# A change to a kernel

A Trainium2 kernel in raw Bass. Each change is traced through the code before it is run; then its result is given, and at the end why.

## The inputs

From the reference program:

~~~python
D_MODEL = 1024
BATCH = 1
SEQ = 1024
DEPTH = 1
DEC_BATCH = 1
DEC_SEQ = 2048
PAST_LEN = 128
N_META = 16
GRID_W = 64
Q_BLOCK = 128
ROPE_THETA = 10000.0
NORM_EPS = 1e-6
GQA_HEADS = 8
GQA_KV_HEADS = 2
GQA_HEAD_DIM = 64
GQA_WIDTH = GQA_HEADS * GQA_HEAD_DIM
MLA_HEADS = 8
MLA_Q_RANK = 256
MLA_KV_RANK = 128
MLA_NOPE_DIM = 64
MLA_ROPE_DIM = 32
MLA_V_DIM = 64
MLA_QK_DIM = MLA_NOPE_DIM + MLA_ROPE_DIM
MLA_WIDTH = MLA_HEADS * MLA_V_DIM
D_MIX = GQA_WIDTH + MLA_WIDTH
IN_SPLITS = (GQA_HEADS * GQA_HEAD_DIM,
             GQA_KV_HEADS * GQA_HEAD_DIM,
             GQA_KV_HEADS * GQA_HEAD_DIM,
             MLA_Q_RANK,
             MLA_KV_RANK,
             MLA_ROPE_DIM)
D_IN = 512 + 128 + 128 + 256 + 128 + 32
IN_SPLIT_POINTS = (512, 640, 768, 1024, 1152)
N_GROUPS = 4
EXPERTS_PER_GROUP = 8
N_EXPERTS = N_GROUPS * EXPERTS_PER_GROUP
TOP_K = 2
D_EXPERT = 256
MOE_BLOCK = 128
kernel_name = "hymba_gqa_mla_hier_moe_encoder"
~~~

The reference program's inputs, by name, type and shape:

~~~text
x_prompt: float32 [1, 1024, 1024]
x_sample: float32 [1, 2048, 1024]
meta_tokens: float32 [16, 1024]
norm_mix_g: float32 [1, 1024]
w_in: float32 [1, 1024, 1184]
gqa_q_norm_g: float32 [1, 64]
gqa_k_norm_g: float32 [1, 64]
mla_q_norm_g: float32 [1, 256]
mla_kv_norm_g: float32 [1, 128]
w_mla_q_up: float32 [1, 256, 768]
w_mla_kv_up: float32 [1, 128, 1024]
gqa_out_norm_g: float32 [1, 512]
mla_out_norm_g: float32 [1, 512]
w_out: float32 [1, 1024, 1024]
norm_ffn_g: float32 [1, 1024]
w_router_group: float32 [1, 1024, 4]
b_router_group: float32 [1, 4]
w_router_expert: float32 [1, 1024, 32]
b_router_expert: float32 [1, 32]
w_expert_gate: float32 [1, 32, 1024, 256]
w_expert_up: float32 [1, 32, 1024, 256]
w_expert_down: float32 [1, 32, 256, 1024]
norm_final_g: float32 [1024]
~~~

## The kernel

This version passes the check below. Parts that the changes do not touch are left out, as marked.

~~~python
import numpy as np
import concourse.bass as bass
from concourse import mybir
from contextlib import ExitStack
F32 = mybir.dt.float32
F32R = mybir.dt.float32r
I32 = mybir.dt.int32
U32 = mybir.dt.uint32
ALU = mybir.AluOpType
ACT = mybir.ActivationFunctionType
AX = mybir.AxisListType
P = 128
D = 1024
KC = D // P
SEQ, DEC_SEQ, META = 1024, 2048, 16
TOK = SEQ + DEC_SEQ
KEYS = TOK + META
TILES = TOK // P
SUP = 4
W = SUP * P
EPS = 1e-6
GH, GKV, GD = 8, 2, 64
MH, QR, KVR, ND, RD, VD = 8, 256, 128, 64, 32, 64
# ... lines 24 to 33 left out
VC = VD + 1
# ... lines 35 to 38 left out
assert (2 * TOK + E * (P - 1)) // P < BLOCKS
STORED_M = 16 * (3 + 7 * TILES // 2)
def stage_project(nc, t, stored_m):
# ... lines 42 to 45 left out
    with ExitStack() as ctx:
        def sb(name, shape, dt=F32):
            return ctx.enter_context(nc.sbuf_tensor("a_" + name, shape, dt))
        def ps(name, shape):
            return ctx.enter_context(nc.psum_tensor("a_" + name, shape, F32))
        def sem(name):
            return ctx.enter_context(nc.semaphore("a_" + name))
# ... lines 53 to 56 left out
        w_vup = sb("w_vup", [P, MH * VD])
        ident = sb("ident", [P, P])
# ... lines 59 to 92 left out
        stage = sb("stage", [P, sum(n for _, n in SIZES)])
        assert KC * D_PAD <= sum(n for _, n in SIZES)
        at = {}
# ... lines 96 to 125 left out
        carrier, pool_carrier = sem("carrier"), sem("pool_carrier")
# ... lines 127 to 129 left out
        def count(units, kinds):
            return sum(kind in kinds for kind, _ in units)
# ... lines 132 to 154 left out
        def _(sp):
# ... lines 156 to 163 left out
            def store_t(B, b):
                meta = B is None
                c = slice(P, P + META) if meta else slice(0, BW)
                n = META if meta else BW
                kc = bass.ds(0, META) if meta else bass.ds(B * BW + META, BW)
# ... lines 169 to 178 left out
                if meta:
                    out += [(t["V"][kc, g], vst_g[0:META, b, 1, :, :].rearrange("p h c -> p (h c)"))]
# ... lines 181 to 186 left out
                assert len(out) == (META_T if meta else STORES_T)
                for o, i in out:
                    sp.dma_start(o, i).then_inc(stored_t[b], 16)
            def store_m(B):
                meta = B is None
                c = slice(P, P + META) if meta else slice(0, BW)
                kc = bass.ds(0, META) if meta else bass.ds(B * BW + META, BW)
# ... lines 194 to 196 left out
                if meta:
                    out += [(t["V"][kc, g], vst_m[0:META, 1, :, :].rearrange("p h c -> p (h c)"))]
# ... lines 199 to 204 left out
                assert len(out) == (META_M if meta else STORES_M)
                for o, i in out:
                    sp.dma_start(o, i).then_inc(stored_m, 16)
            def batch_t(U, B, b):
                sp.wait_ge(tr_done, U + 1)
                sp.sem_inc(carrier, 1)
                sp.wait_ge(v_copied, U + 1)
                sp.sem_inc(carrier, 1)
                store_t(B, b)
            def batch_m(B):
                sp.wait_ge(mla_a, past(B, BY_ACT) + count(FIRST if B is None else FULL, BY_ACT))
                sp.sem_inc(carrier, 1)
# ... lines 217 to 220 left out
                sp.sem_inc(carrier, 1)
                store_m(B)
            def next_x(T):
                sp.wait_ge(std_ready, T)
                sp.sem_inc(carrier, 1)
                load_x(T)
                sp.wait_ge(xt_rest, T)
                sp.sem_inc(carrier, 1)
# ... lines 229 to 232 left out
            sp.dma_start(ident[:, :], t["ident"]).then_inc(setup, 16)
# ... lines 234 to 247 left out
            sp.dma_start(t["KGL"][:, GD, :], t["ones"]).then_inc(ones_stored, 16)
            next_x(2)
            sp.wait_ge(rope_ready, 1)
            sp.sem_inc(carrier, 1)
            load_tab(2, 0)
            next_x(3)
            def body(g, first, last):
                for k in range(4):
# ... lines 256 to 259 left out
                    if not (last and k >= 2):
                        sp.wait_ge(rope_ready, T + 1)
                        sp.sem_inc(carrier, 1)
# ... lines 263 to 276 left out
            assert STORED_M == 16 * (META_M + STORES_M * 2 * ROUNDS)
        def wait_stored_t(engine, g, b):
            engine.wait_ge(stored_t[b], (16 if b == 0 else 16 * META_T) + 16 * STORES_T * g)
        def wait_stored_m(engine, B):
            if B is not None:
                engine.wait_ge(stored_m, 16 * META_M + 16 * STORES_M * B)
        @block.gpsimd
        def _(pool):
            def v_copy(T, s, b, j):
                pool.wait_ge(z_ready, 3 * T + 2)
                pool.sem_inc(pool_carrier, 1)
                for copy in range(2):
                    i = nc.gpsimd.tensor_copy(vst_g[:, b, j, copy:PAIRS:2, 0:VD],
                                              z[:, s, ZV:ZCQ].rearrange("p (h c) -> p h c", c=VD))
                i.then_inc(v_copied, 1)
            pool.sem_inc(stored_t[0], 16)
# ... lines 293 to 295 left out
            def body(g, first, last):
                for k in range(4):
# ... lines 298 to 300 left out
                    if j == 0:
                        wait_stored_t(pool, g, b)
                        pool.sem_inc(pool_carrier, 1)
# ... lines 304 to 306 left out
        def _(act):
# ... lines 308 to 346 left out
            def mla_out(B, part):
# ... lines 348 to 350 left out
                for u, (kind, j) in list(enumerate(units))[part]:
# ... lines 352 to 359 left out
                    elif kind == "k" and B is None:
                        nc.scalar.activation(mk_hi[:, pair, P:P + META].bitcast(F32R), two[:, :, 0:META], ACT.Copy).then_inc(mla_a, 1)
                    elif kind == "k":
                        nc.scalar.activation(mk_hi[:, pair, :].bitcast(F32R), two, ACT.Copy).then_inc(mla_a, 1)
                    else:
                        r = META if B is None else P
                        nc.scalar.activation(vst_m[0:r, j, :, 0:VD],
                                             bank[0:r, :].rearrange("p (h c) -> p h c", c=VD), ACT.Copy).then_inc(mla_a, 1)
# ... lines 368 to 398 left out
        def _(dve):
# ... lines 400 to 417 left out
            def reduce(T, n, s):
                dve.drain()
                dve.wait_ge(sq_ready, 2 * T + 1)
                nc.vector.tensor_reduce(hss[:, 0:10], sq[:, 0:640].rearrange("p (h c) -> p h c", c=GD), AX.X, ALU.add)
                dve.wait_ge(sq_ready, 2 * T + 2)
                nc.vector.tensor_reduce(hss[:, 10:11], sq[:, ZCQ:ZCKV], AX.X, ALU.add)
                nc.vector.tensor_reduce(hss[:, 11:12], sq[:, ZCKV:ZKR], AX.X, ALU.add)
# ... lines 425 to 430 left out
            def rope(T, s):
# ... lines 432 to 457 left out
                nc.vector.tensor_tensor(trin[:, s, 1024:1056], kr_tmp[:, 0:RD], kr_tmp[:, RD:2 * RD], ALU.add)
                nc.vector.tensor_tensor(trin[:, s, 0:640], trin[:, s, 0:640], qs[:, :], ALU.add).then_inc(rope_ready, 1)
            def mla_out(B, part):
# ... lines 461 to 466 left out
                for u, (kind, j) in enumerate(units):
# ... lines 468 to 475 left out
                    if kind == "k":
                        c = slice(P, P + META) if B is None else slice(0, BW)
                        src = two[:, :, 0:META] if B is None else two
# ... lines 479 to 487 left out
            def mla_rope_out():
                dve.drain()
                nc.vector.tensor_tensor(qr_lo[:, :, :], qr_lo[:, :, :], qr_hi[:, :, :], ALU.add)
# ... lines 491 to 537 left out
        def _(pe):
# ... lines 539 to 554 left out
            def tr(U, s, some_before=True):
# ... lines 556 to 558 left out
                for j in range(9):
                    w = P if j < 8 else RD
                    i = nc.tensor.transpose(psR[0:w, j * P:j * P + P], trin[:, s, j * P:j * P + w], ident[:, :])
                i.then_inc(tr_psum, 1)
            def mla(B, U, part):
# ... lines 564 to 574 left out
                for u, (kind, j) in list(enumerate(units))[part]:
# ... lines 576 to 578 left out
                    if kind == "v":
                        r = META if B is None else P
                        i = nc.tensor.matmul(bank[0:r, :], ckvT[:, j * P:j * P + r], w_vup[:, :], start=True, stop=True)
                    else:
                        c = slice(P, P + META) if B is None else slice(0, BW)
                        n = META if B is None else BW
                        for e in range(2):
                            if kind == "k":
                                q = 2 * j + e
                                i = nc.tensor.matmul(bank[:, e * BW:e * BW + n], w_kup[:, q * P:q * P + P], ckvT[:, c],
                                                     start=True, stop=True)
                            else:
                                q = 2 * j + e + {"n": 0, "r": 4, "s": 6}[kind]
                                for h in range(2):
                                    i = nc.tensor.matmul(bank[:, e * BW:e * BW + n], w_qup[:, h, q * P:q * P + P], cqT[:, h, c],
                                                         start=h == 0, stop=h == 1)
                    i.then_inc(mla_psum, 1)
            pe.wait_ge(setup, 16 * 6)
            pe.wait_ge(w_rest, KC)
            zz(0, 0, some_before=False)
            pe.wait_ge(up_loaded, 16 * 3)
            def body(g, first, last):
                for k in range(4):
                    T = 4 * g + 1 + k
                    _, s = tile_use(g, k)
                    ups = (batch_of(g, k, first), T - 2) if k % 2 == 1 else None
                    zz(T, s, ups=ups)
                    tr(T - 1, 1 - s, some_before=not (first and k == 0))
                    if ups is not None:
                        mla(*ups, slice(6, 8))
            rounds(pe, body)
            tr(LAST, LAST % 2)
            mla(2 * ROUNDS - 1, LAST, slice(0, 8))
def stage_attend(nc, t, mix, mix_loaded, stored_m):
    with ExitStack() as ctx:
        def sb(name, shape, dt=F32):
            return ctx.enter_context(nc.sbuf_tensor("b_" + name, shape, dt))
        def ps(name, shape):
            return ctx.enter_context(nc.psum_tensor("b_" + name, shape, F32))
        def sem(name):
# ... lines 619 to 624 stand in the diff
        k1 = [sb(f"k1_{s}", [P, KEYS], F32R) for s in range(2)]
        v = [sb(f"v_{s}", [P, TILES, 2 * VD + 1], F32R) for s in range(2)]
        v_raw = sb("v_raw", [P, TILES + 1, VD])
        v_meta = [sb(f"v_meta_{s}", [P, 2 * VD + 1], F32R) for s in range(2)]
        REST, HIGH, ROUNDED, BOTH = slice(0, VD), slice(VD, 2 * VD), slice(VD, 2 * VD + 1), slice(0, 2 * VD)
        M_HI, M_LO = slice(0, META), slice(32, 32 + META)
        ident = sb("ident", [P, P])
        pair_id = sb("pair_id", [P, VD])
        ones = sb("ones", [P, 1])
        zeros = sb("zeros", [P, 256])
        NP = 5
        MB = 2
        prob = sb("prob", [P, NP, W])
        p_hi = sb("p_hi", [P, NP, W], F32R)
        p_lo = sb("p_lo", [P, NP, W], F32R)
        oT = sb("oT", [P, 2, W])
# ... lines 641 to 650 stand in the diff
        psM = ps("psM", [P, MB, 512])
        acc = ps("acc", [P, W])
        psO = ps("psO", [P, 2, W])
        psT = ps("psT", [P, 512])
        ident_loaded = sem("ident_loaded")
        cleared = sem("cleared")
        cleared_rows = sem("cleared_rows")
        ld_s = [sem("sample_loaded0"), sem("sample_loaded1")]
        ld_p = [sem("prompt_loaded0"), sem("prompt_loaded1")]
        first_s, first_p = sem("first_sample_loaded"), sem("first_prompt_loaded")
        s_psum = sem("s_psum")
        p_ready = sem("p_ready")
        lo_ready = sem("lo_ready")
        lo_ready_dve = sem("lo_ready_dve")
        v_rounded, v_ready = sem("v_rounded"), sem("v_ready")
        den_done = sem("den_done")
        meta_lo_ready = sem("meta_lo_ready")
        pv_done = sem("pv_done")
        ot_ready = sem("ot_ready")
        t_psum = sem("t_psum")
        t_free = sem("t_free")
        o_ready = sem("o_ready")
        o_stored = [sem("o_stored0"), sem("o_stored1")]
        m_psum = sem("m_psum")
        m_free = sem("m_free")
        nmx_ready = sem("nmx_ready")
        row_made = sem("row_made")
        row_loaded = sem("row_loaded")
        pool_carrier = sem("pool_carrier")
        carrier = sem("carrier")
        ITEMS = []
        BLOCKS_END = []
        for base, n, k_at, meta_at in ((SEQ, DEC_SEQ, SAMPLE, 0), (0, SEQ, PROMPT, 0)):
            for qc in range(base, base + n, W):
                ch = [(k_at + c * P, P, (base + c * P) // P) for c in range(n // P)]
                ch.insert(1, (meta_at, META, TILES))
                for c, (kc, kn, vc) in enumerate(ch):
# ... lines 688 to 692 left out
        SAMPLE_LAST = BLOCKS_END[DEC_SEQ // W - 1][0]
        BLOCK_OF = [sum(e < j for e, _ in BLOCKS_END) for j in range(NI)]
        UNITS = []
        for first, tiles, at, cuts in ((SEQ // P, DEC_SEQ // P, SAMPLE, CUT_S), (0, SEQ // P, 0, CUT_P)):
            for i in range(tiles):
                UNITS += [(first + i, at + sum(cuts[:u]), cuts[u], u) for u in range(len(cuts))]
        NU = len(UNITS)
        UNITS_SAMPLE = DEC_SEQ // P * len(CUT_S)
        FIRST_BANKS = 6
        def unit_at(n, u):
            return UNITS[(u + UNITS_SAMPLE) % NU] if n == 0 else UNITS[u]
# ... lines 704 to 708 left out
        calm = [j for j in range(R, R + SPAN) if j - NORM_AT not in END_OF and j != R + NORM_AT - TURN_AT
                and ITEMS[j - DEN_LAG][2] != META]
        for u in range(NU):
            UNIT_AT.setdefault(calm[u * len(calm) // NU], []).append(u)
# ... lines 713 to 715 left out
        META_ITEM = [kn == META for _, _, kn, _, _, _ in ITEMS]
# ... lines 717 to 721 left out
        def rest_of(h, j, gqa):
# ... lines 723 to 725 left out
            before = sum(k < j for k in ON_POOL)
# ... lines 727 to 730 left out
        ROW_USE = sum(j + NORM_AT < ROW_AT for j, _ in BLOCKS_END)
        assert all(j + NORM_AT < ROW_AT or j + TURN_AT > ROW_AT for j, _ in BLOCKS_END)
        EARLY = [b for b, (j, _) in enumerate(BLOCKS_END) if j + NORM_AT < NI]
        assert EARLY == list(range(NB - 2)) and BLOCKS_END[NB - 2][0] + TURN_AT + SUP == NI
# ... lines 735 to 749 left out
        def o_store(engine, h, b):
            engine.wait_ge(o_ready, h * NB + b + 3)
            if engine is not nc.scalar:
                engine.sem_inc(carrier, 1)
            qc = BLOCKS_END[b][1]
            engine.dma_start(t["O"].rearrange("(j p) c -> p j c", p=P)[:, qc // P:qc // P + SUP, bass.ds(h * VD, VD)],
# ... lines 756 to 767 left out
        def _(sp):
# ... lines 769 to 773 left out
            def load(h, i, s, gqa, part):
                if part == "s":
                    q, k, sm = slice(SEQ, TOK), slice(SAMPLE, KEYS), ld_s[s]
                else:
                    q, k, sm = slice(0, SEQ), slice(0, SAMPLE), ld_p[s]
                def dma(dst, src):
                    sp.dma_start(dst.bitcast(F32), src).then_inc(sm, 16)
                if gqa:
                    rq, rk = bass.ds(h * GD, GD), bass.ds(i * GD, GD)
                    if h > 0:
# ... lines 784 to 787 left out
                        if part == "s":
                            dma(k0[s][0:GD, META_S:KT], t["KGH"][rk, 0:META])
                            dma(k0[s][GD:P, META_S:KT], t["KGH"][rk, 0:META])
# ... lines 791 to 793 left out
                else:
# ... lines 795 to 802 left out
                    if part == "s":
                        dma(k0[s][0:ND, META_S:KT], t["KMH"][rk, 0:META])
                        dma(k0[s][ND:QKD + 1, META_S:KT], t["KRH"][:, 0:META])
# ... lines 806 to 808 left out
                vcol = bass.ds(vh * VC, VD)
                if h > 0:
                    sp.wait_ge(v_ready, 2 * h - (1 if part == "s" else 0))
                    sp.sem_inc(carrier, 1)
                if part == "s":
                    sp.dma_start(v_raw[:, SEQ // P:TILES, :],
                                 t["V"][META + SEQ:KEYS, vcol].rearrange("(c p) d -> p c d", p=P)).then_inc(sm, 16)
                else:
                    sp.dma_start(v_raw[:, 0:SEQ // P, :],
                                 t["V"][META:META + SEQ, vcol].rearrange("(c p) d -> p c d", p=P)).then_inc(sm, 16)
                    sp.dma_start(v_raw[0:META, TILES, :], t["V"][0:META, vcol]).then_inc(sm, 16)
            def row(n, s, gqa):
# ... lines 821 to 824 left out
                sp.sem_inc(carrier, 1)
            load_first(slice(0, SEQ), slice(0, META + SEQ), first_p)
            load_first(slice(SEQ, TOK), slice(META + SEQ, KEYS), first_s)
            for rows in (slice(0, GD), slice(GD, P)):
                sp.dma_start(k0[0][rows, META_S:KT].bitcast(F32), t["KGH"][0:GD, 0:META]).then_inc(first_s, 16)
            sp.wait_ge(stored_m, STORED_M)
            sp.sem_inc(carrier, 1)
            sp.dma_start(ident[:, :], t["ident"]).then_inc(ident_loaded, 16)
            sp.wait_ge(cleared, 1)
            sp.sem_inc(ld_s[0], 16 * 6)
            sp.sem_inc(ld_p[0], 16 * 4)
# ... lines 836 to 844 left out
            def head(h, i, s, gqa, nxt, last):
                if last:
                    return
                more = not isinstance(h, int) or h + 2 < HEADS
                kind = gqa if not isinstance(h, int) else h + 2 < GH
                if more:
                    sp.wait_ge(pv_done, h * NI + SAMPLE_LAST + 1 + NP)
                    load(h + 2, i + 1, s, kind, "s")
                row(h + 1, 1 - s, nxt)
                if more:
                    sp.wait_ge(pv_done, h * NI + NI + NP)
                    sp.sem_inc(carrier, 1)
                    load(h + 2, i + 1, s, kind, "p")
                o_store(sp, h, NB - 2)
                o_store(sp, h, NB - 1)
            over_heads(sp, head)
        @block.gpsimd
        def _(pool):
            def remainder(h, s, gqa, j):
                if META_ITEM[j] or not on_pool(gqa, j):
                    return
                slot = slot_of(h, j)
                pool.wait_ge(p_ready, h * NI + j + 3)
                nc.gpsimd.tensor_tensor(p_lo[:, slot, :], prob[:, slot, :], p_hi[:, slot, :].bitcast(F32),
                                        ALU.subtract).then_inc(lo_ready, 1)
            def v_rest(n, c):
                s = n % 2
                if c.start == SEQ // P:
                    pool.wait_ge(v_rounded, 3 * n + 1)
                elif c.start > 0:
                    pool.wait_ge(v_rounded, 3 * n + 2)
                else:
                    pool.wait_ge(v_rounded, 3 * n + 3)
                m = nc.gpsimd.tensor_tensor(v[s][:, c, REST], v_raw[:, c, :], v[s][:, c, HIGH].bitcast(F32), ALU.subtract)
                if c.start == 0:
                    for rows in (M_HI, M_LO):
                        pool.drain()
                        m = nc.gpsimd.tensor_tensor(v_meta[s][rows, REST], v_raw[M_HI, TILES, :],
                                                    v_meta[s][M_HI, HIGH].bitcast(F32), ALU.subtract)
# ... lines 884 to 890 stand in the diff
                for j in range(NI):
                    remainder(h, s, gqa, j)
                    if not last and j in V_AT:
                        v_rest(h + 1, V_AT[j])
            over_heads(pool, head)
        @block.scalar
        def _(act):
            def exp(h, s, gqa, j):
                _, _, kn, _, _, _ = ITEMS[j]
                act.wait_ge(s_psum, h * NI + j + 1)
                act.wait_ge(pv_done, h * NI + j + 1)
                if not gqa:
                    act.wait_ge(den_done, (h - GH) * NI + j + 1)
                slot = slot_of(h, j)
                nc.scalar.activation(p_hi[0:kn, slot, :], psS[0:kn, j % 2, :], ACT.Exp)
                nc.scalar.activation(prob[0:kn, slot, :], psS[0:kn, j % 2, :], ACT.Exp).then_inc(p_ready, 1)
            def o_out(h, b, gqa):
                r = VD + 1 if gqa else P
                act.wait_ge(pv_done, h * NI + BLOCKS_END[b][0] + 1 + NP)
                nc.scalar.activation(oT[0:r, b % 2, :], psO[0:r, b % 2, :], ACT.Copy).then_inc(ot_ready, 1)
            def v_round(n, i, gqa, c):
                s = n % 2
                if c.start == SEQ // P:
                    act.wait_ge(ld_s[s], loads_seen(i, gqa, "s"))
                if c.start == 0:
                    act.wait_ge(ld_p[s], loads_seen(i, gqa, "p"))
                    for rows in (M_HI, M_LO):
                        nc.scalar.activation(v_meta[s][rows, HIGH], v_raw[M_HI, TILES, :], ACT.Copy)
                    act.drain()
                nc.scalar.activation(v[s][:, c, HIGH], v_raw[:, c, :], ACT.Copy).then_inc(v_rounded, 1)
            act.sem_inc(pv_done, NP)
            act.wait_ge(cleared, 1)
            for c in V_AT.values():
                v_round(0, 0, True, c)
            for j in range(R):
                exp(0, 0, True, j)
            for c in range(D // 256):
                for name in ("U2", "H2"):
                    act.dma_start(t[name][0:P, c * 256:c * 256 + 256], zeros[:, :]).then_inc(cleared_rows, 16)
# ... lines 930 to 951 left out
        def _(dve):
            def meta_rest(h, s, j):
                slot = slot_of(h, j)
                nc.vector.tensor_tensor(p_hi[M_LO, slot, :], prob[M_HI, slot, :], p_hi[M_HI, slot, :].bitcast(F32),
                                        ALU.subtract).then_inc(meta_lo_ready, 1)
            def split(h, s, j):
# ... lines 958 to 964 left out
                nc.vector.tensor_tensor(p_lo[:, slot, :], prob[:, slot, :], p_hi[:, slot, :].bitcast(F32),
                                        ALU.subtract).then_inc(lo_ready_dve, 1)
            def den_add(h, s, j):
# ... lines 968 to 975 left out
                else:
                    out = accS[:, :] if last else acc[0:kn, :]
                    m = nc.vector.tensor_tensor(out, acc[0:kn, :], prob[0:kn, slot, :], ALU.add)
                m.then_inc(den_done, 1)
            def follow(h, s, gqa, j):
                if gqa:
                    split(h, s, j)
                else:
                    den_add(h, s, j)
            def lag(gqa):
                return SPLIT_LAG if gqa else DEN_LAG
            def unit(n, u):
                q, _, n_keys, g = unit_at(n, u)
                dve.wait_ge(m_psum, n * NU + u + 1)
                dst = mx_s[:, q - SEQ // P, g:g + 1] if q >= SEQ // P else mx_p[:, q, g:g + 1]
                nc.vector.tensor_reduce(dst, bank_of(n, u)[:, 0:n_keys], AX.X, ALU.max).then_inc(m_free, 1)
            def finish(n):
                dve.drain()
                nc.vector.tensor_reduce(nmx[:, SEQ // P:], mx_s[:, :, :], AX.X, ALU.max, negate=True)
                nc.vector.tensor_reduce(nmx[:, 0:SEQ // P], mx_p[:, :, :], AX.X, ALU.max, negate=True)
                dve.drain().then_inc(nmx_ready, 1)
            def row(n, u):
                dve.wait_ge(t_psum, u + 1)
                if not isinstance(n, int) or n > 0:
                    dve.wait_ge(row_loaded, 16 * n)
                nc.vector.tensor_copy(nmxT[:, :], psT[0:TILES, 0:P])
                dve.drain().then_inc(row_made, 1)
                dve.drain().then_inc(t_free, 1)
            def normalise(h, b, u, gqa):
                dve.drain()
                dve.wait_ge(t_psum, u + 1)
                if gqa:
                    tv = psT[:, 0:SUP * (VD + 1)].rearrange("p (j c) -> p j c", c=VD + 1)
                    den = tv[:, :, VD:VD + 1]
                else:
                    tv = psT[:, 0:SUP * VD].rearrange("p (j c) -> p j c", c=VD)
                    den = psT[:, SUP * VD:SUP * VD + SUP].unsqueeze(2)
                nc.vector.reciprocal(rden[:, :].unsqueeze(2), den)
                dve.drain()
                dve.wait_ge(o_stored[b % 2], 16 * (h * (NB // 2) + b // 2 + 1))
                nc.vector.tensor_tensor(ost[:, b % 2, :, :], tv[:, :, 0:VD],
                                        rden[:, :].unsqueeze(2).broadcast_to([P, SUP, VD]), ALU.mult).then_inc(o_ready, 1)
# ... lines 1018 to 1039 stand in the diff
            dve.sem_inc(den_done, NP)
            for j in range(R - SPLIT_LAG):
                split(0, 0, j)
            def head(h, i, s, gqa, nxt, last):
                for j in range(R, NI):
                    follow(h, s, gqa, j - lag(gqa))
                    if not last:
                        for u in UNIT_AT.get(j, ()):
                            unit(h + 1, u)
                        if j == FINISH_AT:
                            finish(h + 1)
                        if j == ROW_AT:
                            row(h + 1, h * NUSE + 1 + ROW_USE)
                    if h > 0 and j == R + NORM_AT - TURN_AT:
                        normalise(h - 1, NB - 1, use(h - 1, NB - 1, False), h - 1 < GH)
                    if j - NORM_AT in END_OF:
                        normalise(h, END_OF[j - NORM_AT], use(h, END_OF[j - NORM_AT], last), gqa)
                normalise(h, NB - 2, use(h, NB - 2, last), gqa)
                for j in range(NI - lag(gqa), NI):
                    follow(h, s, gqa, j)
                if not last:
                    for j in range(R - lag(nxt)):
                        follow(h + 1, 1 - s, nxt, j)
                else:
                    normalise(h, NB - 1, use(h, NB - 1, last), gqa)
            over_heads(dve, head)
        @block.tensor
        def _(pe):
            def qk(h, s, gqa, j):
                qc, kc, kn, _, _, _ = ITEMS[j]
                pe.wait_ge(p_ready, h * NI + j + 1)
                q, k = slice(qc, qc + W), slice(kc, kc + kn)
                passes = ([(k0, q0, P), (k1, q1, GD + 1)] if gqa else
                          [(k0, q0, QKD + 1), (k0, q1, QKD), (k1, q0, QKD)])
                for n, (kk, qq, r) in enumerate(passes):
                    m = nc.tensor.matmul(psS[0:kn, j % 2, :], kk[s][0:r, k], qq[s][0:r, q],
                                         start=n == 0, stop=n == len(passes) - 1)
                m.then_inc(s_psum, 1)
            def pv_hi(h, s, gqa, j):
                _, _, kn, vc, first, _ = ITEMS[j]
                b = BLOCK_OF[j]
                if kn == META:
# ... lines 1082 to 1087 left out
                p = p_hi[:, slot_of(h, j), :]
                if gqa:
                    nc.tensor.matmul(psO[0:VD + 1, b % 2, :], v[s][:, vc, ROUNDED], p, start=first, stop=False)
                    nc.tensor.matmul(psO[0:VD, b % 2, :], v[s][:, vc, REST], p, start=False, stop=False)
                else:
                    nc.tensor.matmul(psO[:, b % 2, :], v[s][:, vc, BOTH], p, start=first, stop=False)
            def pv_lo(h, s, gqa, j):
                _, _, kn, vc, _, last = ITEMS[j]
                b = BLOCK_OF[j]
                if kn == META:
# ... lines 1098 to 1102 left out
                    if gqa:
                        nc.tensor.matmul(psO[0:VD, b % 2, :], v_meta[s][M_HI, REST], p_hi[M_HI, slot, :], start=False, stop=False)
                        i = nc.tensor.matmul(psO[0:VD + 1, b % 2, :], v_meta[s][0:48, ROUNDED], p_hi[0:48, slot, :],
                                             start=False, stop=False)
                    else:
                        i = nc.tensor.matmul(psO[:, b % 2, :], v_meta[s][0:48, BOTH], p_hi[0:48, slot, :], start=False, stop=False)
                    i.then_inc(pv_done, 1)
                    return
                ready, n = rest_of(h, j, gqa)
                pe.wait_ge(ready, n)
                r, cols = (VD + 1, ROUNDED) if gqa else (P, BOTH)
                nc.tensor.matmul(psO[0:r, b % 2, :], v[s][:, vc, cols], p_lo[:, slot_of(h, j), :],
                                 start=False, stop=last).then_inc(pv_done, 1)
            def unit(n, s, gqa, u):
                q, kc, kn, _ = unit_at(n, u)
                if n > 0:
                    pe.wait_ge(m_free, n * NU + u + 1)
                elif u >= FIRST_BANKS:
                    pe.wait_ge(m_free, MB + u - FIRST_BANKS + 1)
                r = P if gqa else QKD
                nc.tensor.matmul(bank_of(n, u)[:, 0:kn], q0[s][0:r, q * P:q * P + P], k0[s][0:r, kc:kc + kn],
                                 start=True, stop=True).then_inc(m_psum, 1)
            def row(n, u):
                pe.wait_ge(nmx_ready, n + 1)
                pe.wait_ge(t_free, u + 1)
                nc.tensor.transpose(psT[0:TILES, 0:P], nmx[:, :], ident[:, :]).then_inc(t_psum, 1)
            def o_turn(h, b, u, gqa, c):
                if c == 0:
                    pe.wait_ge(ot_ready, h * NB + b + 3)
                    pe.wait_ge(t_free, u + 1)
                    if not gqa:
                        pe.wait_ge(den_done, (h - GH) * NI + BLOCKS_END[b][0] + 1 + NP)
                cc = slice(c * P, c * P + P)
                if gqa:
                    m = nc.tensor.transpose(psT[:, c * (VD + 1):(c + 1) * (VD + 1)], oT[0:VD + 1, b % 2, cc], ident[0:VD + 1, 0:VD + 1])
                else:
                    nc.tensor.matmul(psT[:, c * VD:c * VD + VD], oT[:, b % 2, cc], pair_id[:, :], start=True, stop=True)
                    m = nc.tensor.matmul(psT[:, SUP * VD + c:SUP * VD + c + 1], accS[:, cc], ones[:, :],
                                         start=True, stop=True)
                if c == SUP - 1:
                    m.then_inc(t_psum, 1)
            pe.sem_inc(p_ready, 2)
            pe.sem_inc(o_ready, 2)
# ... lines 1146 to 1157 stand in the diff
            pe.wait_ge(ld_p[0], loads_seen(0, True, "p"))
            for j in range(R):
                qk(0, 0, True, j)
                if j >= HI_LAG:
                    pv_hi(0, 0, True, j - HI_LAG)
                if j >= LO_LAG:
                    pv_lo(0, 0, True, j - LO_LAG)
            def unit_of(h, i1, s, nxt, u):
                if u == 0:
                    pe.wait_ge(ld_s[1 - s], loads_seen(i1, nxt, "s"))
                if UNITS[u][0] == 0 and UNITS[u][3] == 0:
                    pe.wait_ge(ld_p[1 - s], loads_seen(i1, nxt, "p"))
                unit(h + 1, 1 - s, nxt, u)
            def head(h, i, s, gqa, nxt, last):
                i1 = i + s
                for j in range(R, NI):
                    qk(h, s, gqa, j)
                    units = () if last else UNIT_AT.get(j, ())
                    for u in units[:1]:
                        unit_of(h, i1, s, nxt, u)
                    if not last and j == ROW_AT:
                        row(h + 1, h * NUSE + 1 + ROW_USE)
                    pv_hi(h, s, gqa, j - HI_LAG)
                    for u in units[1:]:
                        unit_of(h, i1, s, nxt, u)
                    pv_lo(h, s, gqa, j - LO_LAG)
                    for c in range(SUP):
                        e = j - TURN_AT - c
                        if e in END_OF:
                            o_turn(h, END_OF[e], use(h, END_OF[e], last), gqa, c)
                        if h > 0 and j == R + c:
                            o_turn(h - 1, NB - 1, use(h - 1, NB - 1, False), h - 1 < GH, c)
                if not last:
                    pe.wait_ge(row_loaded, 16 * h + 32)
                for j in range(R):
                    if not last:
                        qk(h + 1, 1 - s, nxt, j)
# ... lines 1195 to 1206 left out
MIX_PARTS = ("w_out", "g_out", "ident")
MIX_SHAPES = ([P, KC, D], [P, KC], [P, P])
def stage_mix_out(nc, t, logits, mix, mix_loaded):
    with ExitStack() as ctx:
        def sb(name, shape, dt=F32):
            return ctx.enter_context(nc.sbuf_tensor("c_" + name, shape, dt))
        def ps(name, shape):
            return ctx.enter_context(nc.psum_tensor("c_" + name, shape, F32))
        def sem(name):
            return ctx.enter_context(nc.semaphore("c_" + name))
        NR = G + E
        H = D // 2
        w_raw, g_out, ident = [mix[name] for name in MIX_PARTS]
# ... lines 1220 to 1355 left out
        def _(dve):
# ... lines 1357 to 1368 left out
            def h_out(T, j, s):
# ... lines 1370 to 1373 left out
                nc.vector.tensor_tensor(h2[:, s, :], psY[:, :, :].rearrange("p b n -> p (b n)"), x[:, s, :],
                                        ALU.add).then_inc(h2_ready, 1)
# ... lines 1376 to 1386 left out
            def lg_out(T):
                dve.wait_ge(r_psum, T + 1)
                nc.vector.tensor_scalar(lg[0:NR, :], psR[:, 0:P], b_r[:, 0:1], None, ALU.add).then_inc(lg_ready, 1)
# ... lines 1390 to 1438 left out
        def _(pe):
            def o_turn(T, s, first=False):
# ... lines 1441 to 1444 left out
                for c in range(KC):
                    i = nc.tensor.transpose(psA[:, c // 4, (c % 4) * P:(c % 4) * P + P], ov[:, c, :], ident[:, :])
# ... lines 1447 to 1459 left out
            def u_turn(T, s):
# ... lines 1461 to 1464 left out
                for c in range(KC):
                    i = nc.tensor.transpose(psU[:, c // 4, (c % 4) * P:(c % 4) * P + P], uv[:, c, :], ident[:, :])
# ... lines 1467 to 1476 left out
            def l_turn(T):
# ... lines 1478 to 1480 left out
                nc.tensor.transpose(psL[:, 0:P], lg[:, :], ident[:, :]).then_inc(l_psum, 1)
# ... lines 1482 to 1504 left out
def stage_route(nc, t, logits, eb, idx, gates):
    with ExitStack() as ctx:
        def sb(name, shape, dt=F32):
            return ctx.enter_context(nc.sbuf_tensor("r_" + name, shape, dt))
        def sem(name):
            return ctx.enter_context(nc.semaphore("r_" + name))
# ... lines 1511 to 1515 left out
        ones = sb("ones", [P, P])
# ... lines 1517 to 1540 left out
        both = sb("both", [P, N * E])
        total = sb("total", [P, N * E])
        before = sb("before", [P, N + 1, E])
# ... lines 1544 to 1583 left out
        def _(pe):
            pe.wait_ge(both_ready, 1)
            pe.wait_ge(loaded, 16 * 6)
            for h in range(2):
                part = slice(h * HN * E, (h + 1) * HN * E)
                nc.tensor.matmul(psR[:, h, 0:HN * E], tri[:, :], both[:, part], start=True, stop=True)
                i = nc.tensor.matmul(psT[:, h, 0:HN * E], ones[:, :], both[:, part], start=True, stop=True)
# ... lines 1591 to 1599 left out
        def _(dve):
# ... lines 1601 to 1611 left out
            nc.vector.memset(ones[:, :], 1.0)
# ... lines 1613 to 1625 left out
            red(gsum[:, :], ge[:, :, :], ALU.add)
# ... lines 1627 to 1630 left out
            tt(le[:, :, :], wide[:, :, 0, :], wide[:, :, 1, :], ALU.add)
            tt(le2[:, :, :], wide[:, :, 2, :], wide[:, :, 3, :], ALU.add)
            tt(le[:, :, :], le[:, :, :], le2[:, :, :], ALU.add)
            red(m1[:, :], le[:, :, :], ALU.max)
            first_max(oh1[:, :, :], eq[:, :, :], le[:, :, :], m1[:, :], EPG)
            nc.vector.scalar_tensor_tensor(le2[:, :, :], oh1[:, :, :], -3.0e38, le[:, :, :], ALU.mult, ALU.add)
# ... lines 1637 to 1642 left out
            nc.vector.tensor_scalar(den[:, :], e2[:, :], 1.0, None, ALU.add)
# ... lines 1644 to 1655 left out
            tt(both[:, :], pick1[:, :, :, :].rearrange(flat), pick2[:, :, :, :].rearrange(flat), ALU.add)
# ... lines 1657 to 1661 left out
            for n in range(N):
                tt(before[:, n + 1, :], before[:, n, :], total[:, n * E:(n + 1) * E], ALU.add)
            nc.vector.tensor_scalar(cnt_i[:, :], before[:, N, :], float(P - 1), None, ALU.add)
# ... lines 1665 to 1669 left out
            nc.vector.tensor_tensor_scan(ends[:, :], ones[:, 0:E], padded[:, :], 0.0, ALU.mult, ALU.add)
            dve.drain()
            tt(starts[:, :], ends[:, :], padded[:, :], ALU.subtract)
            for h in range(2):
                part = slice(h * HN * E, (h + 1) * HN * E)
                nc.vector.tensor_tensor(base[:, part], psR[:, h, 0:HN * E],
                                        before[:, h * HN:(h + 1) * HN, :].rearrange("p n e -> p (n e)"), ALU.add)
            dve.drain()
            b3 = base[:, :].rearrange("p (n e) -> p n e", e=E)
            tt(b3, b3, starts[:, :].unsqueeze(1).broadcast_to([P, N, E]), ALU.add)
            for k, pick in enumerate((pick1, pick2)):
                tt(both[:, :], pick[:, :, :, :].rearrange(flat), base[:, :], ALU.mult)
                red(slot_f[:, k, :], both[:, :].rearrange("p (n e) -> p n e", e=E), ALU.add)
# ... lines 1683 to 1688 left out
            nc.vector.scalar_tensor_tensor(row_f[:, :, :], blk_f[:, :, :], -float(P), slot_f[:, :, :], ALU.mult, ALU.add)
# ... lines 1690 to 1706 left out
            red(eb_f[:, :], cmp[:, :, :], ALU.add)
# ... lines 1708 to 1713 left out
            nc.vector.tensor_tensor_scan(cnt_f[:, :], ones_b[:, :], new_f[:, :], 0.0, ALU.mult, ALU.add)
# ... lines 1715 to 1719 left out
            nc.vector.tensor_scalar(live_i[:, :], ends[0:1, E - 1:E], float(2 * P - 1), None, ALU.add)
# ... lines 1721 to 1725 left out
            nc.vector.tensor_scalar(eb[:, ADDED_AT:ADDED_AT + 1], live_i[:, :], 16.0, -32.0, ALU.mult, ALU.add)
# ... lines 1727 to 1730 left out
            nc.vector.tensor_tensor(idx[:, :], psI[:, 0:BLOCKS], pad[:, :], ALU.add)
            dve.drain()
def stage_experts(nc, t, eb, idx, gates):
    with ExitStack() as ctx:
        def sb(name, shape, dt=F32):
            return ctx.enter_context(nc.sbuf_tensor("e_" + name, shape, dt))
        def ps(name, shape):
            return ctx.enter_context(nc.psum_tensor("e_" + name, shape, F32))
        def sem(name):
            return ctx.enter_context(nc.semaphore("e_" + name))
        HC = DE // P
        HK = KC // 2
        ident = sb("ident", [P, P])
# ... lines 1744 to 1760 left out
        ident_loaded = sem("ident_loaded")
# ... lines 1762 to 1773 left out
        carrier, pool_carrier = sem("carrier"), sem("pool_carrier")
# ... lines 1775 to 1790 left out
        def _(sp):
            sp.dma_start(ident[:, :], t["ident"]).then_inc(ident_loaded, 16)
            sp.sem_inc(y_psum, WS)
            def body(b, j, s):
                new = sp.value_load(eb[0:1, bass.ds(b + NEW_AT, 1)], min_val=0, max_val=1)
                with sp.If(new > 0):
# ... lines 1797 to 1806 left out
                    sp.sem_inc(carrier, 1)
                sp.sem_inc(w_ready, 1)
            over_blocks(sp, body)
            final = sp.value_load(eb[0:1, STORED_AT:STORED_AT + 1], min_val=32, max_val=16 * (BLOCKS // 2))
            for s in range(2):
                sp.wait_ge(y_stored[s], final)
                sp.sem_inc(carrier, 1)
        @block.gpsimd
        def _(pool):
            pool.sem_inc(xT_psum, 2)
            def gather(b, j, s):
                pool.wait_ge(xT_psum, b + 1)
                nc.gpsimd.tensor_copy(cur[:, s:s + 1], idx[:, bass.ds(b, 1)]).then_inc(cur_ready, 1)
                pool.wait_ge(ident_loaded, 16)
# ... lines 1821 to 1823 left out
            def add(b, s, added):
                if added is not None:
                    pool.wait_ge(y_stored[1 - s], added)
                pool.sem_inc(y_landed, 1)
                nc.gpsimd.tensor_copy(to[:, s:s + 1], idx[:, bass.ds(b, 1)]).then_inc(to_ready, 1)
                pool.wait_ge(to_ready, b + 5)
                pool.sem_inc(pool_carrier, 1)
                pool.wait_ge(y_ready, b + 5)
                pool.sem_inc(pool_carrier, 1)
                pool.indirect_dma_start(t["H2"], bass.IndirectOffsetOnAxis(to[:, s:s + 1], 0), y[:, s, :], None,
                                        compute_op=ALU.add).then_inc(y_stored[s], 16)
            pairs = pool.value_load(eb[0:1, PAIRS_AT:PAIRS_AT + 1], min_val=BLOCKS_SURE // 2, max_val=BLOCKS // 2)
            pool.sem_inc(to_ready, 4)
            for b in range(6):
                gather(b, b // 2, b % 2)
                if b == 4:
                    add(0, 0, None)
            add(1, 1, 16)
            with pool.Fori(3, BLOCKS // 2) as j:
                with pool.If(j < pairs + 1):
                    gather(2 * j, j, 0)
                with pool.If(j < pairs):
                    add(2 * j - 4, 0, 16 * j - 32)
                    gather(2 * j + 1, j, 1)
                    add(2 * j - 3, 1, 16 * j - 16)
            added = pool.value_load(eb[0:1, ADDED_AT:ADDED_AT + 1], min_val=16, max_val=16 * (BLOCKS // 2))
            for k in range(2):
                add(2 * pairs - 4 + 2 * k, 0, added + 16 * k)
                add(2 * pairs - 3 + 2 * k, 1, added + 16 + 16 * k)
        @block.scalar
        def _(act):
            act.sem_inc(y_landed, 2)
# ... lines 1856 to 1887 left out
            act.sem_inc(hid_ready, 1)
# ... lines 1889 to 1926 left out
        def _(pe):
            def x_turn(b, n, s):
# ... lines 1929 to 1931 left out
                for c in range(KC):
                    i = nc.tensor.transpose(psX[:, c // 4, (c % 4) * P:(c % 4) * P + P], xv[:, c, :], ident[:, :])
                i.then_inc(xT_psum, 1)
            def hid_turn(b, s):
                pe.wait_ge(hid_ready, b + 2)
                hv = hid[:, s, :].rearrange("p (m c) -> p c m", c=HC)
                for c in range(HC):
                    i = nc.tensor.transpose(psH[:, c * P:(c + 1) * P], hv[:, c, :], ident[:, :])
# ... lines 1940 to 1972 left out
            pe.sem_inc(xT_ready, 1)
            pe.sem_inc(y_ready, 4)
            pe.wait_ge(ident_loaded, 16)
# ... lines 1976 to 1979 left out
def stage_combine(nc, t):
    with ExitStack() as ctx:
        def sb(name, shape, dt=F32):
            return ctx.enter_context(nc.sbuf_tensor("f_" + name, shape, dt))
        def sem(name):
            return ctx.enter_context(nc.semaphore("f_" + name))
# ... lines 1986 to 2038 left out
def hymba_trunk(nc, t):
    for name, (shape, dt) in SCRATCH.items():
        t[name] = nc.dram_tensor(name, shape, dt).ap()
    with ExitStack() as ctx:
        stored_m = ctx.enter_context(nc.semaphore("mla_stored"))
        stage_project(nc, t, stored_m)
# ... lines 2045 to 2048 left out
        with ExitStack() as inner:
            mix = {n: inner.enter_context(nc.sbuf_tensor("c_" + n, shape, F32))[tuple(slice(None) for _ in shape)]
                   for n, shape in zip(MIX_PARTS, MIX_SHAPES)}
            mix_loaded = inner.enter_context(nc.semaphore("mix_loaded"))
            stage_attend(nc, t, mix, mix_loaded, stored_m)
# ... lines 2054 to 2057 left out
def layouts(i):
# ... lines 2059 to 2061 left out
    rows = lambda a: np.broadcast_to(a, (P,) + a.shape)
    meta = np.zeros((P, D), f)
    meta[:META] = i["meta_tokens"]
    xall = np.concatenate([meta, i["x_prompt"][0], i["x_sample"][0]])
    gq, gk = i["gqa_q_norm_g"][0], i["gqa_k_norm_g"][0]
    g_rows = rows(np.stack([gq, gq[sw], gk, gk[sw]]))
# ... lines 2068 to 2070 left out
    kv = i["w_mla_kv_up"][0].reshape(KVR, MH, ND + VD)
# ... lines 2072 to 2077 left out
    n = np.arange(DEC_SEQ)
    pr = np.concatenate([np.full(P, -1), n[:SEQ] // 64, n // 64]).astype(f)
    pc = np.concatenate([np.arange(P), n[:SEQ] % 64, n % 64]).astype(f)
# ... lines 2081 to 2085 left out
    a = {
        "xall": xall, "xallT": xall.reshape(TILES + 1, P, P, KC).transpose(0, 2, 3, 1).reshape(-1, D),
        "ones": np.ones((PAIRS, KEYS), f), "rope_rows": rope_rows, "rope_cols": rope_cols, "ident": np.eye(P, dtype=f),
        "g_mix": i["norm_mix_g"][0].reshape(P, KC), "g_cq": i["mla_q_norm_g"][0].reshape(2, P).T,
        "g_ckv": i["mla_kv_norm_g"][0].reshape(P, 1), "g_rows": g_rows, "inv_n": inv_n,
        "w_in": np.concatenate([i["w_in"][0], np.zeros((D, D_PAD - D_IN), f)], axis=1), "w_qup": qup, "w_kup": kv[:, :, :ND].reshape(KVR, MH * ND),
        "w_vup": kv[:, :, ND:].reshape(KVR, MH * VD),
        "w_out": i["w_out"][0],
        "g_out": np.concatenate([i["gqa_out_norm_g"][0], i["mla_out_norm_g"][0]]).reshape(P, KC),
        "g_ffn": rows(i["norm_ffn_g"][0]),
        "g_fin": rows(i["norm_final_g"]),
        "w_gate": i["w_expert_gate"][0].reshape(E * D, DE), "w_up": i["w_expert_up"][0].reshape(E * D, DE),
        "w_down": i["w_expert_down"][0].reshape(E * DE, D),
        "prio": rows(np.arange(EPG, 0, -1).astype(f)), "tri": np.triu(np.ones((P, P), f), 1),
        "tok": (np.arange(1, TILES + 1)[None, :] * P + np.arange(P)[:, None]).astype(f),
        "row_id": np.arange(P).astype(f).reshape(P, 1), "cols": rows(np.arange(P).astype(f)),
# ... lines 2102 to 2117 left out
def kernel(**inputs):
# ... lines 2119 to 2127 left out
    return out[None, :SEQ], out[None, SEQ:]
~~~

## The check

Each version is built for the chip and then run in the instruction-level simulator with its race detector on. The run must end, and the outputs must be finite and agree with the reference within bounds. A version can fail by a data race, a semaphore race, a deadlock, NaN or inf, wrong values, a read of memory that it has not written, or a refusal by the build. The simulator fills memory that was never written with NaN and refuses most reads of bytes that still belong to an earlier tile.

## Change 1, to the kernel above

~~~diff
--- before.py
+++ after.py
@@ -619,6 +619,10 @@
             return ctx.enter_context(nc.semaphore("b_" + name))
         PROMPT, SAMPLE, META_S = META, META + SEQ, META + TOK
         KT = KEYS + META
+        CUT_S, CUT_P = [414, 414, 412, 412, 412], [348, 346, 346]
+        assert sum(CUT_S) == META + DEC_SEQ and sum(CUT_P) == META + SEQ
+        mx_s = sb("mx_s", [P, DEC_SEQ // P, len(CUT_S)])
+        mx_p = sb("mx_p", [P, SEQ // P, len(CUT_P)])
         q0 = [sb(f"q0_{s}", [P, TOK], F32R) for s in range(2)]
         q1 = [sb(f"q1_{s}", [P, TOK], F32R) for s in range(2)]
         k0 = [sb(f"k0_{s}", [P, KT], F32R) for s in range(2)]
@@ -641,10 +645,6 @@
         accS = sb("accS", [P, W])
         rden = sb("rden", [P, SUP])
         ost = sb("ost", [P, 2, SUP, VD])
-        CUT_S, CUT_P = [414, 414, 412, 412, 412], [348, 346, 346]
-        assert sum(CUT_S) == META + DEC_SEQ and sum(CUT_P) == META + SEQ
-        mx_s = sb("mx_s", [P, DEC_SEQ // P, len(CUT_S)])
-        mx_p = sb("mx_p", [P, SEQ // P, len(CUT_P)])
         nmx = sb("nmx", [P, TILES])
         nmxT = sb("nmxT", [TILES, P], F32R)
         psS = ps("psS", [P, 2, W])
@@ -884,7 +884,24 @@
                     pool.drain()
                 if c.stop == TILES or c.start == 0:
                     m.then_inc(v_ready, 1)
-            pool.wait_ge(cleared, 1)
+            pool.wait_ge(stored_m, STORED_M)
+            pool.sem_inc(pool_carrier, 1)
+            nc.gpsimd.memset(zeros[:, :], 0.0)
+            nc.gpsimd.memset(ones[:, :], 1.0)
+            pool.wait_ge(ident_loaded, 16)
+            pool.sem_inc(pool_carrier, 1)
+            nc.gpsimd.tensor_tensor(pair_id[:, :], ident[:, 0:VD], ident[:, VD:2 * VD], ALU.add)
+            nc.gpsimd.memset(p_hi[:, :, :].bitcast(F32), 0.0)
+            nc.gpsimd.memset(p_lo[:, :, :].bitcast(F32), 0.0)
+            for s in range(2):
+                nc.gpsimd.memset(v_meta[s][:, BOTH].bitcast(F32), 0.0)
+                nc.gpsimd.memset(v_meta[s][:, 2 * VD:2 * VD + 1].bitcast(F32), 0.0)
+                pool.drain()
+                for rows in (M_HI, M_LO):
+                    nc.gpsimd.memset(v_meta[s][rows, 2 * VD:2 * VD + 1].bitcast(F32), 1.0)
+                nc.gpsimd.memset(v[s][:, :, 2 * VD:2 * VD + 1].bitcast(F32), 1.0)
+            pool.drain()
+            pool.sem_inc(cleared, 1)
             for c in V_AT.values():
                 v_rest(0, c)
             def head(h, i, s, gqa, nxt, last):
@@ -1018,22 +1035,9 @@
                 dve.drain().then_inc(t_free, 1)
             for b in range(2):
                 dve.sem_inc(o_stored[b], 16)
-            dve.wait_ge(stored_m, STORED_M)
-            nc.vector.memset(zeros[:, :], 0.0)
-            nc.vector.memset(ones[:, :], 1.0)
-            dve.wait_ge(ident_loaded, 16)
-            nc.vector.tensor_tensor(pair_id[:, :], ident[:, 0:VD], ident[:, VD:2 * VD], ALU.add)
-            nc.vector.memset(p_hi[:, :, :].bitcast(F32), 0.0)
-            nc.vector.memset(p_lo[:, :, :].bitcast(F32), 0.0)
-            for s in range(2):
-                nc.vector.memset(v_meta[s][:, BOTH].bitcast(F32), 0.0)
-                nc.vector.memset(v_meta[s][:, 2 * VD:2 * VD + 1].bitcast(F32), 0.0)
-                dve.drain()
-                for rows in (M_HI, M_LO):
-                    nc.vector.memset(v_meta[s][rows, 2 * VD:2 * VD + 1].bitcast(F32), 1.0)
-                nc.vector.memset(v[s][:, :, 2 * VD:2 * VD + 1].bitcast(F32), 1.0)
-            dve.drain().then_inc(cleared, 1)
             for u in range(NU):
+                if u == NU // 2:
+                    dve.wait_ge(stored_m, STORED_M)
                 unit(0, u)
             finish(0)
             row(0, 0)
@@ -1146,12 +1150,13 @@
             pe.sem_inc(m_free, MB)
             pe.sem_inc(ot_ready, 2)
             pe.sem_inc(t_free, 1)
-            pe.wait_ge(ident_loaded, 16)
             pe.wait_ge(first_p, 16 * 4)
             for u in range(NU):
                 if u == NU - UNITS_SAMPLE:
                     pe.wait_ge(first_s, 16 * 6)
                 unit(0, 0, True, u)
+            pe.wait_ge(ident_loaded, 16)
+            pe.wait_ge(cleared, 1)
             row(0, 0)
             pe.wait_ge(row_loaded, 16)
             pe.wait_ge(ld_s[0], loads_seen(0, True, "s"))
~~~

### Trace

1. The hunks, in order.
- Hunk 1: `CUT_S`, `CUT_P`, `mx_s` [128, 16, 5] and `mx_p` [128, 8, 3] become the first allocations of `stage_attend`; `q0`, `q1`, `k0`, `k1`, `v` and the rest shift up.
- Hunk 2: the same four lines leave their old place after `ost`.
- Hunk 3: GpSimd loses `pool.wait_ge(cleared, 1)` and gains the setup block: waits on `stored_m` and `ident_loaded`, writes to `zeros`, `ones`, `pair_id`, `p_hi`, `p_lo`, `v_meta`, `v`, then `pool.drain()` and `pool.sem_inc(cleared, 1)`.
- Hunk 4: DVE loses that block with its waits on `stored_m` and `ident_loaded`; a wait on `stored_m` enters the loop at `u == NU // 2`.
- Hunk 5: PE's `ident_loaded` wait moves behind the first unit loop, and `pe.wait_ge(cleared, 1)` is added.

2. Counts. `UNITS_SAMPLE` = 16 × 5 = 80, the prompt gives 8 × 3 = 24, so NU = 104 and `NU // 2` = 52. For n = 0, `unit_at` gives `UNITS[(u + 80) % 104]`: u = 0..23 are prompt units, u = 24..103 sample units. This agrees with PE's `u == NU - UNITS_SAMPLE` = 24. `STORED_M` = 16 × (3 + 7 × 24 // 2) = 16 × 87 = 1392.

3. What did the removed waits guard? `stored_m` is created in `hymba_trunk` and passed to both stages. Its increments come from `store_m`: `sp.dma_start(o, i).then_inc(stored_m, 16)`, with sources in the SBUF of `stage_project`, `vst_m` among them. In `stage_attend`, SP issues `load_first` for both parts and the two `k0[0]` meta loads before `sp.wait_ge(stored_m, STORED_M)`. So the last MLA stores can be in flight, reading `stage_project` buffers, while `stage_attend` begins on released SBUF. In the old code PE waited on `ident_loaded`, whose DMA follows SP's `stored_m` wait, and DVE waited on both. Both engines were therefore behind the stores.

4. Which writes now come before any `stored_m` wait?
- PE, u = 0..57: matmuls into `bank_of(0, u)` in PSUM. A DMA has no route to PSUM, so the stores cannot read those banks.
- DVE, u = 0..51: `tensor_reduce` into `mx_p[:, q, g]` for u = 0..23 (q = 0..7), then `mx_s[:, q - 8, g]` for u = 24..51 (28 units, sample tiles 0 to 5).
- SP's early loads into `q0[0]` and `k0[0]`, whose addresses moved.
`finish(0)` writes `nmx` and `row(0, 0)` writes `nmxT`; both follow the wait at u = 52, which closes them.

5. Do the early writes overlap the store sources? `mx_s` takes 320 bytes per partition and `mx_p` 96, 416 in all, at the bottom of this stage's region, above the `mix` tensors (32768 + 32 + 512 = 33312 bytes). `q0[0]` (12288 bytes) used to begin there and was already loaded before the `stored_m` wait, so those bytes are free of store sources, provided `load_first` fills `q0[0]` from column 0. Everything else moves up 416 bytes: `q0[0]` now ends in the old `q0[1]`, and `k0[0]` (3104 × 4 = 12416 bytes) ends in the old `k0[1]`. The allocation lines of `stage_project` and the body of `load_first` are left out, so the addresses of `vst_m` and `mk_hi` cannot be formed. The printed lines show no overlap; a 416-byte strip at each end stays open.

6. Are earlier PSUM users ordered before PE's first units? PE's own earlier matmuls complete in program order, as the Trainium skill page "PSUM — Partial Sum Buffer" states. ScalarE and VectorE reads of the projection banks feed the `store_m` sources, and the old chain through `ident_loaded` covered them. With that chain gone, the order depends on PE's `first_p` wait, whose DMAs SP issues behind its own waits in `stage_project`, or on the end of the first block. The block lines are left out, and so are SP's last calls of `batch_t` and `batch_m`, which wait on those engines.

7. Operand legality on GpSimd. Every operand is in SBUF: `zeros`, `ones`, `pair_id`, `ident`, `p_hi`, `p_lo`, `v_meta`, `v`. None is in PSUM. The float32r tensors are written through `.bitcast(F32)`. `M_HI` is partitions 0..15 and `M_LO` 32..47, both starting on a quadrant boundary, and `v_rest` writes the same rows on this engine. `pair_id` [128, 64] matches the two 64-column halves of `ident`. Its read of `ident` follows `pool.wait_ge(ident_loaded, 16)`.

8. Neighbours on GpSimd. The Trainium skill page "GPSIMD Engine Reference" warns that consecutive Pool instructions are no barrier between the Q7 cores. Which pairs touch the same bytes? The zero memset of column 128 of `v_meta[s]` and the memsets of 1.0 into rows `M_HI`, `M_LO` of that column: `pool.drain()` stands between them. The `BOTH` memset covers columns 0..127, disjoint from column 128. The `v_rest` write to `v_meta[s][rows, REST]` follows the last `pool.drain()`, and also the `v_rounded` wait. `v[s]` column 128 is disjoint from `REST` and `HIGH`.

9. Is `cleared` a completion signal? The old form was `dve.drain().then_inc(cleared, 1)`; the new one is `pool.drain()` followed by `pool.sem_inc(cleared, 1)`. The PSUM page cited in step 6 warns that an increment on a trailing sequencer instruction does not wait for engine work, and states that a drain waits until the engine is idle. The drain stands directly before the increment, so the memsets are finished when it fires. `cleared` has one increment, and every waiter asks for 1, so no other increment can meet these waits.

10. Readers of the cleared buffers.
- ScalarE: `act.wait_ge(cleared, 1)` precedes `v_round`, `exp` into `p_hi` and the DMAs from `zeros`.
- SP: `sp.wait_ge(cleared, 1)` precedes the `ld_s`, `ld_p` increments.
- PE: the new wait precedes `pv_hi`, `pv_lo` (which read `p_hi[0:48]`, `v_meta[s][0:48]`) and `o_turn` (`pair_id`, `ones`). The units read only `q0` and `k0`, behind `first_p` = 64 and `first_s` = 96. `row(0, 0)` reads `ident` after the moved wait.
- DVE has no wait on `cleared`. Its first writes to `p_lo` and `p_hi[M_LO]` are in `split` and `meta_rest`, whose waits are left out. They come after `row(0, 0)`, which holds `dve.wait_ge(t_psum, u + 1)`; `t_psum` first rises on PE's transpose, issued after `pe.wait_ge(cleared, 1)`. That chain orders them behind the memsets.

11. Can the waits form a cycle? GpSimd needs `stored_m` = 1392 and `ident_loaded` = 16, both from DMAs that SP issues without waiting on this stage. PE unit u ≥ 6 needs `m_free` ≥ u − 3, which starts at 2 and rises per DVE reduce: u = 6 needs one reduce, u = 103 needs 98. DVE stalls at u = 52 only until the stores land. `cleared` depends on neither PE nor DVE, so the chain is acyclic.

12. Weighing. Space is unchanged, the operands are legal, and no printed line shows a certain fault. The riskiest new access among the printed ones is DVE's write to `p_lo` and `p_hi` against GpSimd's memsets, closed by `pe.wait_ge(cleared, 1)` through `t_psum`. The possible fault is a race between the in-flight MLA stores and the early writes of step 5, which rests on addresses left out. The forecast is a pass, with a data race as the alternative.

Verdict before the run: it passes the check (chance of passing: 62 in 100).

### Result

The version failed with a data race.

~~~text
RaceCondition: Serialization hazard (Pool instruction with Q7 core 0 writing SBUF partitions 32-47 then Pool instruction with Q7 core 2 writing SBUF partitions 32-47): the earlier instruction is Pool instruction #65 and engine Pool is only synchronized with Pool instructions through #63 when the current instruction issues; two Q7 cores both reading, or both writing, the same 16 SBUF partitions at the same time can corrupt data and hang the Pool engine (seen on trn2 hardware). Make the Pool engine wait for the earlier instruction's completion before it issues the current one.
Earlier instruction:
I-3995 :  PL Memset out=[dt.float32@b_v_meta_0_set+4256:[[129, 16], [1, 1]]] mode=Const constant=1065353216 
Current instruction:
I-3996 :  PL Memset out=[dt.float32@b_v_0_set+128:[[3096, 128], [129, 24]]] mode=Const constant=1065353216 
~~~

## Trying a fix

The message pairs two Pool memsets of value 1.0 in the new setup block. Offset 4256 in `b_v_meta_0_set` is 32 × 129 + 128, so I-3995 (Pool #65) is the `M_LO` write, 16 partitions from 32, which falls to core 0 because cores are counted from the operand's start. I-3996 is `v[s][:, :, 2 * VD:2 * VD + 1]`, 128 partitions from 0, in which core 2 takes partitions 32-47. Pool is synchronized only through #63, before the row writes. Moving the block from `nc.vector` to `nc.gpsimd` set this off. Step 8 asked only about shared bytes. A repair needs completion between them. A drain after the row loop serves both values of `s`, and also parts the first `M_LO` write from the next round's full `BOTH` memset, which reordering alone would not.

~~~diff
--- before.py
+++ after.py
@@ -900,4 +900,5 @@
                 for rows in (M_HI, M_LO):
                     nc.gpsimd.memset(v_meta[s][rows, 2 * VD:2 * VD + 1].bitcast(F32), 1.0)
+                pool.drain()
                 nc.gpsimd.memset(v[s][:, :, 2 * VD:2 * VD + 1].bitcast(F32), 1.0)
             pool.drain()
~~~

Each `M_LO` write then has a drain on both sides; all other setup operands start at partition 0, so their cores keep the same partitions, and the `M_HI` and `M_LO` writes both use core 0. `v_rest` already drains between its row writes. No count or space total changes. The remaining risk is a fault hidden behind this one, such as the bare `sem_inc` on `cleared` or the order of the DVE writes through `t_psum`; both look sound. Chance of passing: 85 in 100.

The patched version passed the check.

The run confirms the added `pool.drain()`: the patched version passed, though it was not run on a chip. The drain is a real ordering and cures the fault for both values of `s`. It gives up only the overlap on Pool between the two row writes and the memsets behind them, and the setup stays on GpSimd. The bare `sem_inc` on `cleared` and the order through `t_psum` passed in the same run.

## Why change 1 failed

The rule comes from the message: two Q7 cores must not both write, or both read, the same 16 partitions at once, even in different tensors. Before the change these lines ran on VectorE, which has no Q7 cores, so the rule did not touch them. The message reports that the overlap can corrupt data and hang the Pool engine, as seen on trn2 hardware.

The trace in hindsight. Step 8 went wrong. It cited the right warning, then asked "Which pairs touch the same bytes?" and closed with "`v[s]` column 128 is disjoint from `REST` and `HIGH`". It took disjoint bytes to make neighbouring Pool instructions safe, and did not compare their partition ranges. The `v_rest` code gave the hint: it puts `pool.drain()` before each `M_HI`, `M_LO` write, although the bytes are disjoint from the preceding `v[s]` write. Step 7 saw `v_rest` write those rows and took only legality from it. Step 12 therefore ranked the wrong access as riskiest, and its "no printed line shows a certain fault" is false: the setup block is printed in full, and the faulty pair stands in it.

The deciding counts of steps 2 and 11 and the DVE ranges of step 4 hold. Steps 1 and 5 overstate the shift, though: `nmx` and `nmxT` are allocated after the old place of the moved lines, so they keep their addresses, and only `q0` through `ost` move up 416 bytes. The other suspicion, the 416-byte shift against the MLA stores, stands unchanged in the patched version, and the check raised nothing there.

To carry over. When instructions move to GpSimd, compare the start partition and partition count of each pair of instructions that has no completion between them, not only their bytes. The cores are counted from each operand's start, so operands with different starts can put two cores on the same 16 partitions. Where both cores write there, or both read, the pair needs a drain or completion wait between them; operands with the same start keep the same cores. Drains around such accesses elsewhere on that engine point to the requirement.
